# A change to a kernel

A Trainium2 kernel in Tile. Each change is traced through the code before it is run; then its result is given, and at the end why.

## The inputs

From the reference program:

~~~python
D_MODEL = 1024
BATCH = 1
SEQ = 1024
DEPTH = 1
EPS = 1e-6
CHUNK = 128
SSD_INNER = D_MODEL
SSD_HEADDIM = 64
SSD_HEADS = SSD_INNER // SSD_HEADDIM
SSD_GROUPS = 2
SSD_STATE = 128
SSD_CONV = 4
SSD_CONV_DIM = SSD_INNER + 2 * SSD_GROUPS * SSD_STATE
LRU_WIDTH = D_MODEL
LRU_BLOCKS = 4
LRU_BLOCK = LRU_WIDTH // LRU_BLOCKS
LRU_CONV = 4
LRU_C = 8.0
RET_HEADS = 4
RET_QK_DIM = D_MODEL // (2 * RET_HEADS)
RET_V_DIM = D_MODEL // RET_HEADS
RET_WIDTH = RET_HEADS * RET_V_DIM
ROPE_BASE = 10000.0
FFN_DIM = 3 * D_MODEL
FFN_CONV = 3
N_BRANCHES = 3
IN_SPLITS = (SSD_INNER, SSD_CONV_DIM, SSD_HEADS, LRU_WIDTH, LRU_WIDTH,
             RET_HEADS * RET_QK_DIM, RET_HEADS * RET_QK_DIM, RET_WIDTH, RET_WIDTH,
             N_BRANCHES * D_MODEL)
IN_PROJ_DIM = sum(IN_SPLITS)
kernel_name = 'hybrid_ssd_rglru_retention_gated_block'
~~~

The reference program's inputs, by name, type and shape:

~~~text
x: float32 [1, 1024, 1024]
norm_mix: float32 [1, 1024]
w_in: float32 [1, 1024, 10768]
ssd_conv_w: float32 [1, 4, 1536]
ssd_conv_b: float32 [1, 1536]
ssd_dt_bias: float32 [1, 16]
ssd_a_log: float32 [1, 16]
ssd_d: float32 [1, 16]
ssd_norm: float32 [1, 1024]
lru_conv_w: float32 [1, 4, 1024]
lru_conv_b: float32 [1, 1024]
lru_w_a: float32 [1, 4, 256, 256]
lru_b_a: float32 [1, 1024]
lru_w_i: float32 [1, 4, 256, 256]
lru_b_i: float32 [1, 1024]
lru_lambda: float32 [1, 1024]
w_branch: float32 [1, 3, 1024, 1024]
w_o: float32 [1, 1024, 1024]
norm_ffn: float32 [1, 1024]
ffn_w_in: float32 [1, 1024, 6144]
ffn_conv_w: float32 [1, 3, 3072]
ffn_conv_b: float32 [1, 3072]
ffn_w_out: float32 [1, 3072, 1024]
norm_final: float32 [1024]
~~~

## The kernel

This version passes the check below. Parts that the changes do not touch are left out, as marked.

~~~python
import heapq
import numpy as np
import concourse.bass as bass
import concourse.tile as tile
from concourse import mybir
F32 = mybir.dt.float32
F32R = mybir.dt.float32r
AF = mybir.ActivationFunctionType
ALU = mybir.AluOpType
PSUM = bass.MemoryType.PSUM
DRAM = bass.MemoryType.DRAM
P = 128
# ... lines 13 to 15 left out
H = 512
NF = 24
EPS = 1e-6
W = H + 4
O = 4
SLOTS = {
# ... lines 22 to 44 left out
class Plan:
# ... lines 46 to 48 left out
    def buf(self, name, tag, shape=(P, W), dt=F32):
        return Buf(name, tag, shape, dt)
    def op(self, engs, fn, r=(), w=(), prio=0.0, table=None):
        o = Op()
        o.engs, o.fn, o.prio, o.table = engs, fn, prio, table
# ... lines 54 to 83 left out
    def schedule(self, slots):
# ... lines 85 to 99 left out
        done = []
# ... lines 101 to 118 left out
        while events:
            t = heapq.heappop(events)
            while done and done[0][0] <= t:
                _, _, o = heapq.heappop(done)
# ... lines 123 to 138 left out
            for e in engines:
# ... lines 140 to 188 left out
                dur = o.engs[e]
# ... lines 190 to 203 left out
        return sorted(ops, key=lambda o: (o.start, o.idx))
def fap(ap, n):
    return ap
class K:
# ... lines 208 to 210 left out
        self.now = 0.0
        self.nconv = 0
    def act(self, out, in_, func=AF.Copy, r=(), w=(), n=H, prio=None, scale=None, bias=None):
        kw = {}
        dur = 0.093 + 0.000833 * n
        def fn(e):
            kw = {}
            if scale is not None:
                kw["scale"] = scale() if callable(scale) else scale
# ... lines 220 to 226 stand in the diff
        engs = {"DVE": d}
        if pool and not any(b.tag in PSUMS for b in list(r) + list(w)):
            engs["POOL"] = 0.15 + 0.0021 * n
        return self.pl.op(engs, fn, r, w, self.now if prio is None else prio)
    def gps(self, fn, r, w, n=H, prio=None):
        return self.pl.op({"POOL": 0.15 + 0.0021 * n}, fn, r, w, self.now if prio is None else prio)
    def pe(self, fn, dur, r, w, prio=None):
        return self.pl.op({"PE": dur}, fn, r, w, self.now if prio is None else prio)
    def dma(self, out, in_, r, w, kb=256, prio=None):
        self.pl.op({"DMA": max(0.46, kb / 360.0)}, lambda e: e.dma_start(out(), in_()), r, w,
                   self.now if prio is None else prio)
    def E(self, name, tag="E"):
        return self.pl.buf(name, tag)
    def R(self, name, tag, n=H):
        return self.pl.buf(name, tag, (P, n), F32R)
    def PS(self, name, tag="pc"):
        return self.pl.buf(name, tag, (P, H))
    def dram(self, name):
        b = self.pl.buf(name, None)
        b.t = self.dpool.tile([P, H], F32, name=name)
        return b
    def store(self, d, src, prio=None):
        self.dma(lambda: d.t, lambda: src.t[:, O:], [src], [d], prio=prio)
    def load(self, name, tag, d, prio=None):
        b = self.E(name, tag)
        self.dma(lambda: b.t[:, O:], lambda: d.t, [d], [b], prio=prio)
        return b
    def load_in(self, name, tag, ap, prio=None):
        b = self.E(name, tag)
        n = 1
        for s in ap.shape[1:]:
            n *= s
# ... lines 259 to 265 stand in the diff
        lead, step = self.SETS[name][1:3]
        def get(p, half, t, pr, again=False):
            key = p + 4 * half, t
            if not callable(raws):
                return raws[key[0]][t]
            if again or key not in raw:
                raw[key] = raws(*key, pr)
            return raw[key]
        def split(key, p, b, pr):
# ... lines 275 to 277 left out
            self.act(lambda: h.t, ap, r=[b], w=[h], prio=pr)
            self.vec(lambda e: e.tensor_tensor(l.t, ap(), h.t.bitcast(F32), ALU.subtract),
                     [b, h], [l], pool=True, prio=pr)
# ... lines 281 to 286 left out
        for m, key in enumerate(self.OPS):
            for n, p in enumerate(order):
                pr = t - lead + step * m + 0.6 * n
                x = lambda half, tok, again=False: get(p, half, tok, pr - self.RAW, again)
                if key == "T1":
                    t1 = sub(key, p, x(0, 1), x(0, 0), pr)
                    a, b = x(0, 0), x(1, 1)
                    self.vec(lambda e, a=a, b=b, t1=t1: e.tensor_tensor(
                        a.t[:, O:], b.t[:, O:], t1.t, ALU.subtract), [b, t1], [a], prio=pr)
                elif key == "T2":
                    split(key, p, x(0, 0), pr)
                elif key == "T3":
                    sub(key, p, x(1, 1), x(0, 1), pr)
                elif key == "T4":
                    sub(key, p, x(1, 0, True), x(0, 0), pr)
# ... lines 302 to 311 stand in the diff
            q.raw, q.sums, q.A, q.ps, q.e, q.done = {}, {}, {}, {}, {}, set()
        def load(q, t, strips):
            for s in strips:
                b = q.k.pl.buf(f"wr{s}_{q.name}{len(q.done)}", "WR", (P, KT * P))
                q.k.dma(lambda b=b: b.t, lambda s=s: q.src[:, s * KT * P : (s + 1) * KT * P], [], [b], kb=512,
                        prio=t - q.k.STRIP + 0.1 * s)
                q.raw[s] = b
            q.sums, q.A = {}, {}
        def block(q, key):
            b, h = q.raw[int(key[1]) - 1], int(key[2]) - 1
            return b, (lambda: b.t[:, h * H : (h + 1) * H])
        SUMS = {"S1": ("A21", "A22", ALU.add), "S2": ("S1", "A11", ALU.subtract),
                "S3": ("A11", "A21", ALU.subtract), "S4": ("A12", "S2", ALU.subtract)}
        def operand(q, key, t):
            if key[0] == "A":
                return q.block(key)
            if key not in q.sums:
# ... lines 329 to 332 left out
                elif key == "S1":
                    s = q.k.PS(f"{q.name}{key}_{len(q.done)}", "ch")
                else:
                    s = a if key == "S2" else b
                q.k.vec(lambda e: e.tensor_tensor(s.t, aap(), bap(), op), [a, b], [s], prio=t - 1.0)
                q.sums[key] = (s, lambda: s.t)
            return q.sums[key]
        def prep(q, prods, t, step):
            for n, j in enumerate(prods):
                key = q.k.PROD[j][0]
                pr = t + n * step - q.k.PREP
                b, ap = q.operand(key, pr)
                h = q.k.R(f"{q.name}{key}h", "AH")
                l = q.k.R(f"{q.name}{key}l", "AL")
                q.k.act(lambda h=h: h.t, ap, r=[b], w=[h], prio=pr)
# ... lines 348 to 361 stand in the diff
                ps = q.ps[bank]
                ah, al = q.A[j]
                for m, p in enumerate(q.order):
                    bh, bl = q.bset[bop, p]
                    def fn(e, m=m, p=p, bh=bh, bl=bl, ah=ah, al=al, ps=ps, start=start):
                        c = slice(p * P, (p + 1) * P)
                        kw = dict(skip_group_check=True)
# ... lines 369 to 396 stand in the diff
        mid = [j for j in self.ALL if j not in first and j not in late]
        prog = [(q, first, (0,)) for q in qs[:early]]
        prog += [(q, mid, (0, 1)) for q in qs[:early]]
        prog += [(q, [j for j in self.ALL if j not in late], (0, 1)) for q in qs[early:]]
        prog += [(q, late, (0, 1)) for q in qs if late]
        t = self.now
        for q, prods, strips in prog:
            step = paces[qs.index(q)] / 7
            q.load(t, strips)
            q.prep(prods, t, step)
            q.run(prods, t, step)
            t += step * len(prods)
        self.now = t
    def out_buf(self, name, buf, ap, ps, func=AF.Copy, tag="E"):
        o = self.E(f"o_{name}", tag) if ps else buf
        if ps or func != AF.Copy:
            self.act(lambda: o.t[:, O:], ap, func, r=[buf], w=[o])
        return o
    def use_func(self, dst, func=AF.Copy):
        def use(s, half, buf, ap, ps):
            d = dst(s, half)
            self.store(d, self.out_buf(d.name, buf, ap, ps, func))
        return use
    def conv(self, raw, halo, w, b, taps, name):
        cv = self.E(f"cv_{name}")
        if halo is None:
            self.vec(lambda e: e.memset(raw.t[:, O - 3 : O], 0.0), [], [raw], n=3, pool=True)
        else:
            self.vec(lambda e: e.tensor_copy(raw.t[:, O - 3 : O], halo()), [self.halo], [raw], n=3)
        self.act(lambda: cv.t[:, O:], lambda: raw.t[:, O:], AF.Identity, r=[raw], w=[cv],
                 scale=lambda: w(taps - 1), bias=b)
# ... lines 428 to 434 stand in the diff
        def use(s, half, buf, ap, ps):
            ch = chan(s)
            d = dst(s, half)
            raw = self.out_buf(d.name, buf, ap, ps)
            h0 = nq % 4 * 8 + s * 4
            hs = slice(h0, h0 + 3)
            cv = self.conv(raw, (lambda: self.halo.t[:, hs]) if half else None,
                           lambda k: w(ch, k), lambda: b(ch), taps, d.name)
            if not half:
                self.vec(lambda e: e.tensor_copy(self.halo.t[:, hs], raw.t[:, W - 3 :]), [raw], [self.halo], n=3)
            if func is not None:
                self.act(lambda: cv.t[:, O:], lambda: cv.t[:, O:], func, r=[cv], w=[cv])
            self.store(d, cv)
        return use
    def rstd(self, acc, n, name):
        ps = self.PS(f"ss_{name}")
        self.pe(lambda e: e.matmul(ps.t, self.c["ones"], acc.t[:, O:], start=True, stop=True), 0.86,
                [acc], [ps])
        self.act(lambda: acc.t[:, O:], lambda: ps.t, AF.Ln, r=[ps], w=[acc], scale=1.0 / n,
                 bias=lambda: self.c["eps"])
        self.act(lambda: acc.t[:, O:], lambda: acc.t[:, O:], AF.Exp, r=[acc], w=[acc], scale=-0.5)
    def sum_sq(self, ps, sqs, first, last):
        def fn(e):
# ... lines 458 to 462 left out
    def rstd_ps(self, ps, n, tmp):
        r = lambda: tmp.t[:, O : O + 4]
        self.act(r, lambda: ps.t[:, :4], AF.Sqrt, r=[ps], w=[tmp], n=4, scale=1.0 / n,
                 bias=lambda: self.c["eps"])
        self.vec(lambda e: e.reciprocal(r(), r()), [tmp], [tmp], dur=0.1)
# ... lines 468 to 470 left out
    def add_sq(self, acc, b, name, tag="L", tmp=None, pool=True):
        if acc.writer is None:
            self.act(lambda: acc.t[:, O:], lambda: b.t[:, O:], AF.Square, r=[b], w=[acc])
        else:
            sq = tmp or self.E(f"sq_{name}", tag)
            self.act(lambda: sq.t[:, O:], lambda: b.t[:, O:], AF.Square, r=[b], w=[sq])
            self.vec(lambda e: e.tensor_tensor(acc.t[:, O:], acc.t[:, O:], sq.t[:, O:], ALU.add),
                     [acc, sq], [acc], pool=pool)
# ... lines 479 to 485 stand in the diff
        op = 0.07 + 0.00105 * n
        def absx(e_):
            e, s, s2 = tmp()
            v.scalar_tensor_tensor(e, x(), -1.0, x(), ALU.mult, ALU.max)
        def head(e_):
            e, s, s2 = tmp()
            v.tensor_scalar(s, e, 2.0, None, ALU.add)
            v.reciprocal(s, s)
            v.tensor_tensor(s, s, e, ALU.mult)
            v.tensor_tensor(s2, s, s, ALU.mult)
            v.tensor_scalar(e, s2, 1.0 / 19, None, ALU.mult)
        def steps(ds):
            def fn(e_):
# ... lines 499 to 502 left out
        def tail(e_):
# ... lines 504 to 517 left out
    def load_consts(self):
# ... lines 519 to 541 left out
        self.Bdt = self.fixed("dt_", None)
        self.Bcc = self.fixed("cc_", None)
        self.Bcar = self.fixed("car_", None)
    def fixed(self, name, t):
        b = self.pl.buf(name, None)
# ... lines 547 to 549 left out
    def start(self):
        pl, c = self.pl, self.c
        x = [[None, None] for _ in range(KT)]
        acc = [self.E(f"acc_mix{t}", "K") for t in range(2)]
        self.now = -100.0
        wdt = pl.buf("wdt", "L", (P, KT * 16))
        self.dma(lambda: wdt.t, lambda: self.i["w_dt"], [], [wdt], kb=64)
# ... lines 557 to 562 stand in the diff
            for k in range(KT):
                self.now = self.START[0] + self.START[1] * t + 0.7 * k
                x[k][t] = self.load_in(f"x{k}_{t}", "C" if k % 4 < 3 else "E",
                                       self.i["xT"][k][:, t * H : (t + 1) * H])
                self.add_sq(acc[t], x[k][t], f"x{k}_{t}")
# ... lines 568 to 570 left out
            ps = self.PS(f"ss_mix{t}")
            self.now = -100.0 + self.START[2] * t
            self.sum_sq(ps, [acc[t]], True, True)
            self.rstd_ps(ps, D, acc[t])
            for k in range(KT):
                self.now = self.START[3] + self.START[4] * t + 0.7 * k
# ... lines 577 to 583 left out
        self.now = self.TDT
# ... lines 585 to 622 left out
        pr = self.PS("ps_acs")
        self.pe(lambda e: [e.transpose(pr.t[:, s * P : (s + 1) * P], tm.t[:, s * P : (s + 1) * P].bitcast(F32),
                                       c["ident"]) for s in range(4)], 0.4, [tm], [pr])
        self.Brow = self.R("acs_row", "HL")
        self.act(lambda: self.Brow.t, lambda: pr.t, r=[pr], w=[self.Brow])
        tmp2 = self.E("sp_tmp2", "L")
        g2 = lambda j: tmp2.t[:, O + j * 8 : O + j * 8 + 8]
# ... lines 630 to 634 left out
    def ssd(self, pd, zd, yd, p0, unit):
# ... lines 636 to 639 left out
        for g in range(2):
            car = self.E(f"car{g}", "C")
# ... lines 642 to 666 left out
    def ssd_pair(self, j, t, g, cm, btm, cbt, car, pd, zd, yd, acc, now):
# ... lines 668 to 671 left out
        self.now = now
# ... lines 673 to 676 left out
        xs = self.load(f"xs{nm}", "L", pd["xs", j, t])
# ... lines 678 to 680 left out
        xdt, xds = self.E(f"xdt{nm}", "C"), self.E(f"xds{nm}", "C")
# ... lines 682 to 687 left out
        pss = self.PS(f"ps_st{nm}")
        self.pe(lambda e: [e.matmul(pss.t[:, s * P : (s + 1) * P], at(btm, s), at(xds, s), start=True, stop=True)
                           for s in range(ns)], 0.22 * ns, [btm, xds], [pss])
        sv = self.E(f"sv{nm}", "C")
        carap = lambda: car.t[:, O + co : O + co + P]
        if t == 0:
            self.vec(lambda e: e.tensor_copy(at(sv, 1), pss.t[:, :P]), [pss], [sv], n=P)
        else:
            self.act(lambda: at(sv, 0), carap, r=[car], w=[sv], n=P)
        for s in range(1 if t == 0 else 0, ns):
            for hh in range(2):
                q = slice(hh * 64, hh * 64 + 64)
                last = t == 0 and s == 3
# ... lines 701 to 714 stand in the diff
            for s in range(4):
                self.act(lambda mt=mt, s=s: at(mt, s), lambda pa=pa, s=s: pa.t[:, s * P : (s + 1) * P], AF.Relu,
                         r=[pa, self.Bdt], w=[mt], n=P, scale=-1.0,
                         bias=lambda hh=hh, s=s: self.acs[:, 4 * t + s, h0 + hh, None])
            self.act(lambda mt=mt: mt.t[:, O:], lambda mt=mt: mt.t[:, O:], AF.Exp, r=[mt], w=[mt], scale=-1.0)
            self.vec(lambda e, mt=mt: e.tensor_tensor(mt.t[:, O:], mt.t[:, O:], cbt.t[:, O:], ALU.mult),
                     [mt, cbt], [mt], pool=True)
            m.append(mt)
        pso = self.PS(f"ps_of{nm}")
        s0 = 1 if t == 0 else 0
        self.pe(lambda e: [e.matmul(pso.t[:, s * P : (s + 1) * P], at(sv, s), at(cm, s), start=True, stop=True)
                           for s in range(s0, 4)], 0.22 * (4 - s0), [sv, cm], [pso])
        lo = s0 * P
        self.vec(lambda e: e.tensor_tensor(e_.t[:, O + lo :], pso.t[:, lo:], e_.t[:, O + lo :], ALU.mult),
                 [pso, e_], [e_])
        psy = self.PS(f"ps_y{nm}")
        def diag(e):
            for s in range(4):
                for hh in range(2):
# ... lines 734 to 740 stand in the diff
                 [xs, e_], [xs], pool=True)
        sz = self.load(f"sz{nm}", "L", zd[j, t])
        self.vec(lambda e: e.tensor_tensor(xs.t[:, O:], xs.t[:, O:], sz.t[:, O:], ALU.mult), [xs, sz], [xs],
                 pool=True)
        self.store(yd[j][t], xs)
        if j == 0:
            self.act(lambda: acc[t].t[:, O:], lambda: xs.t[:, O:], AF.Square, r=[xs], w=[acc[t]])
        else:
            self.act(lambda: sz.t[:, O:], lambda: xs.t[:, O:], AF.Square, r=[xs], w=[sz])
            self.vec(lambda e: e.tensor_tensor(acc[t].t[:, O:], acc[t].t[:, O:], sz.t[:, O:], ALU.add),
                     [acc[t], sz], [acc[t]], pool=True)
    def lru(self, xd, gd, yd, p0, unit):
        c = self.c
        n = 0
        for b in range(4):
            wts = []
            self.now = p0 + n * unit
            for e_ in range(2):
                j = 2 * b + e_
                raw = self.load_in(f"lw{j}", "L", self.i["w_lru"][j])
                wh, wl = self.R(f"lwh{j}", "C"), self.R(f"lwl{j}", "C")
# ... lines 762 to 765 left out
            for t in range(2):
                self.now = p0 + n * unit
                n += 1
                xb, xr = [], []
                for e_ in range(2):
# ... lines 771 to 776 left out
                    xr.append((h, l))
                for e_ in range(2):
                    self.lru_tile(2 * b + e_, t, wts[e_], xb[e_], xr, gd, yd)
    def lru_tile(self, j, t, wt, x, xr, gd, yd):
        c = self.c
        nm = f"{j}_{t}"
        wh, wl = wt
        ps = []
        for g in range(2):
            p_ = self.PS(f"ps_l{nm}{g}")
            def fn(e, g=g, p_=p_):
                for k in range(2):
                    s = slice((2 * g + k) * P, (2 * g + k + 1) * P)
                    h, l = xr[k]
# ... lines 791 to 797 stand in the diff
        self.act(lambda: tt.t[:, o], lambda: ps[0].t, AF.Sigmoid, r=[ps[0]], w=[tt],
                 bias=lambda: c["lru_b_a"][:, j : j + 1])
        self.act(lambda: ig.t[:, o], lambda: ps[1].t, AF.Sigmoid, r=[ps[1]], w=[ig],
                 bias=lambda: c["lru_b_i"][:, j : j + 1])
        self.act(lambda: q.t[:, o], lambda: tt.t[:, o], AF.Exp, r=[tt, self.Bcc], w=[q],
                 scale=lambda: self.cc[:, j : j + 1])
        self.act(lambda: tt.t[:, o], lambda: tt.t[:, o], AF.Tanh, r=[tt, self.Bcc], w=[tt],
                 scale=lambda: self.cc[:, j : j + 1])
        self.act(lambda: sq.t[:, o], lambda: q.t[:, o], AF.Square, r=[q], w=[sq])
        self.vec(lambda e: e.scalar_tensor_tensor(tt.t[:, o], sq.t[:, o], 1.0, tt.t[:, o], ALU.add, ALU.mult),
                 [sq, tt], [tt])
        self.act(lambda: tt.t[:, o], lambda: tt.t[:, o], AF.Sqrt, r=[tt], w=[tt], scale=-1.0)
        mul = lambda a, b_: self.vec(lambda e: e.tensor_tensor(a.t[:, o], a.t[:, o], b_.t[:, o], ALU.mult),
                                     [a, b_], [a], pool=True)
        mul(ig, x)
# ... lines 813 to 823 stand in the diff
    def ret(self, qd, kd, vd, sgd, yd, gl, p0, unit):
        n = 0
        for h in range(4):
            tbl = self.load_in(f"tbl{h}", "C", self.i["ret_tbl"][h])
            car = self.E(f"rcar{h}", "C")
            for t in range(2):
                self.now = p0 + n * unit
                n += 1
                self.ret_half(h, t, tbl, car, qd, kd, vd, sgd, yd, gl[h])
    def ret_half(self, h, t, tbl, car, qd, kd, vd, sgd, yd, gamma):
# ... lines 834 to 845 left out
        self.act(lambda ktm=ktm: ktm.t[:, o], lambda pt=pt: pt.t, r=[pt], w=[ktm],
                 scale=lambda h=h: c["k_dec"][:, h : h + 1])
# ... lines 848 to 852 left out
        self.vec(lambda e, sc=sc, psc=psc, tbl=tbl: e.tensor_tensor(
            c3(sc.t[:, o]), c3(psc.t), at(tbl, 0)[:, None, :].to_broadcast([P, 4, P]), ALU.mult),
            [psc, tbl], [sc])
        qx = self.E(f"qx{nm}", "C")
        self.vec(lambda e, qx=qx, q=q, tbl=tbl: e.tensor_tensor(
            c3(qx.t[:, o]), c3(q.t[:, o]), at(tbl, 1)[:, None, :].to_broadcast([P, 4, P]), ALU.mult),
            [q, tbl], [qx], pool=True)
# ... lines 860 to 868 left out
        for e_ in range(2):
# ... lines 870 to 879 left out
            for s in range(1 if t == 0 else 0, ns):
                last = t == 0 and s == 3
# ... lines 882 to 886 left out
        for e_ in range(2):
            py = self.PS(f"ps_ry{nm}{e_}")
            def fn(e, py=py, x=vt[e_], s_=st[e_], sc=sc, qx=qx, t=t):
# ... lines 890 to 900 left out
        for e_ in range(2):
            self.add_sq(acc, ys[e_], f"r{nm}", tag="L")
        self.rstd(acc, 256, f"ret{nm}")
        for e_ in range(2):
            sg = self.load(f"sg{nm}{e_}", "L", sgd[2 * h + e_, t])
            for a in (acc, sg):
                self.vec(lambda e, y=ys[e_], a=a: e.tensor_tensor(
                    y.t[:, o], y.t[:, o], a.t[:, o], ALU.mult), [ys[e_], a], [ys[e_]], pool=True)
            self.store(yd[2 * h + e_][t], ys[e_])
    def record(self, gl):
        i, c = self.i, self.c
        o = slice(O, W)
        dr = self.dram
        R4 = range(4)
# ... lines 915 to 923 stand in the diff
                return pd.setdefault((kind, base + s, half), self.dram(f"{kind}{base + s}_{half}"))
            return dst
        cw = lambda ch, k: c["ssd_conv_w"][:, ch * 4 + k : ch * 4 + k + 1]
# ... lines 927 to 960 stand in the diff
        yd = [[[dr(f"yd{b}_{k}_{t}") for t in range(2)] for k in range(KT)] for b in range(3)]
        rs = self.ssd(pd, sub("z"), yd[0], tssd + self.CORE[0], self.UNIT[0])
        self.ret(sub("q"), sub("k"), sub("v"), sub("g"), yd[2], gl, tret + self.CORE[1], self.UNIT[1])
        self.lru(sub("lx"), sub("ly"), yd[1], tlru + self.CORE[2], self.UNIT[2])
        self.now = tend
        md = None
        for nb, b in enumerate((0, 2, 1)):
            self.now = now = self.now + self.SETS[f"y{b}"][0]
            def raws(k, t, pr, b=b):
                x = self.load(f"yl{b}_{k}{t}", "C", yd[b][k][t], prio=pr)
                if b == 0:
                    self.act(lambda: x.t[:, o], lambda: x.t[:, o], r=[x], w=[x], prio=pr + 3.0,
                             scale=lambda: c["ssd_norm"][:, k : k + 1])
# ... lines 974 to 977 left out
            specs = []
            res = [[None, None] for _ in range(KT)]
            for j in R4:
                def use(s, half, buf, ap, ps, j=j, nb=nb, b=b, md=md, nd=nd, res=res):
                    k = j + 4 * s
                    g = self.load(f"gl{b}_{k}{half}", "L" if nb < 2 or j < 2 else "L", pd["gt", b, k, half],
                                  prio=self.now - self.XL)
                    if b == 0:
                        self.vec(lambda e: e.tensor_tensor(g.t[:, o], g.t[:, o], rs[half].t[:, o], ALU.mult),
                                 [g, rs[half]], [g], pool=True)
                    if ps:
                        out = self.E(f"m{b}_{k}{half}", self.rtag(j, 0) if nb == 2 else "E")
                    else:
                        out = buf
                    self.vec(lambda e: e.tensor_tensor(out.t[:, o], ap(), g.t[:, o], ALU.mult),
                             [buf, g], [out], pool=not ps)
                    if nb:
                        m = self.load(f"ml{b}_{k}{half}", "L", md[k, half], prio=self.now - self.XL)
                        self.vec(lambda e: e.tensor_tensor(out.t[:, o], out.t[:, o], m.t[:, o], ALU.add),
                                 [out, m], [out], pool=True)
                    if nb < 2:
                        nd[k, half] = dr(f"md{nb}_{k}{half}")
                        self.store(nd[k, half], out)
                    else:
                        res[k][half] = out
# ... lines 1003 to 1005 left out
        now = self.now + self.SETS["mg"][0]
        bset = self.build_set(res, R4, "mg", now)
        self.now = now
        acc = [self.E(f"acc_ffn{t}", "K") for t in range(2)]
        x2 = [[None, None] for _ in range(KT)]
        xd = {}
        specs = []
        for j in R4:
            def use(s, half, buf, ap, ps, j=j):
                k = j + 4 * s
                x = self.load_in(f"xx{k}{half}", "L", i["xT"][k][:, half * H : (half + 1) * H], prio=self.now - self.XL)
                out = self.E(f"x2_{k}{half}", self.rtag(j, 1)) if ps else buf
                self.vec(lambda e: e.tensor_tensor(out.t[:, o], ap(), x.t[:, o], ALU.add), [buf, x], [out],
                         pool=not ps)
                xd[k, half] = dr(f"xd{k}{half}")
                self.store(xd[k, half], out)
                self.add_sq(acc[half], out, f"f{k}{half}", tmp=x)
# ... lines 1023 to 1029 stand in the diff
            for k in range(KT):
                self.scale_by(x2[k][t], lambda k=k: c["norm_ffn"][:, k : k + 1], ps)
        now = self.now + self.SETS["h2"][0]
        bset = self.build_set(x2, R4, "h2", now)
        self.now = now
# ... lines 1035 to 1037 left out
        specs = []
        for f in range(NF):
            cvs = {}
            def use(s, half, buf, ap, ps, f=f, cvs=cvs):
                if s == 0:
                    raw = self.out_buf(f"fa{f}{half}", buf, ap, ps)
                    hs = slice(f % 4 * 8, f % 4 * 8 + 3)
                    cv = self.conv(raw, (lambda: self.halo.t[:, hs]) if half else None,
                                   lambda k: fw(f, k), lambda: fb(f), 3, f"fa{f}{half}")
                    if not half:
                        self.vec(lambda e: e.tensor_copy(self.halo.t[:, hs], raw.t[:, W - 3 :]), [raw],
                                 [self.halo], n=3)
# ... lines 1050 to 1056 stand in the diff
                             pool=True)
                    gd[f, half] = dr(f"g{f}{half}")
                    self.store(gd[f, half], a)
            specs.append((i["ffn_in"][f], f"ff{f}", use, "E"))
        self.quads(specs, bset, R4, [self.QT] * NF, self.SETS["h2"][3])
        acc = [self.E(f"acc_fin{t}", "K") for t in range(2)]
        x3 = [[None, None] for _ in range(KT)]
        for ch in range(3):
            now = self.now + self.SETS[f"g{ch}"][0]
            def raws(k, t, pr, ch=ch):
                return self.load(f"gl{ch}_{k}{t}", "C", gd[8 * ch + k, t], prio=pr)
# ... lines 1068 to 1070 left out
            specs = []
            for j in R4:
                def use(s, half, buf, ap, ps, j=j, ch=ch, xd=xd, nd=nd):
                    k = j + 4 * s
                    x = self.load(f"xl{ch}_{k}{half}", "L", xd[k, half], prio=self.now - self.XL)
                    out = self.E(f"x3_{ch}{k}{half}", self.rtag(j, 2) if ch == 2 else "E") if ps else buf
                    self.vec(lambda e: e.tensor_tensor(out.t[:, o], ap(), x.t[:, o], ALU.add), [buf, x], [out],
                             pool=not ps)
                    if ch < 2:
                        nd[k, half] = dr(f"xe{ch}{k}{half}")
                        self.store(nd[k, half], out)
                    else:
                        self.add_sq(acc[half], out, f"e{k}{half}", tmp=x, pool=j < 2)
                        x3[k][half] = out
# ... lines 1085 to 1091 stand in the diff
            gn = lambda k: c["norm_final"][:, k : k + 1]
            shared = self.SHARED[t]
            self.now += self.FINW
            for k in shared:
                b = x3[k][t]
                self.act(lambda b=b: b.t[:, o], lambda b=b: b.t[:, o], r=[b], w=[b], scale=lambda k=k: gn(k))
# ... lines 1098 to 1100 left out
            for k in shared + [k for k in range(KT) if k not in shared]:
                b = x3[k][t]
                if k in shared:
                    self.gps(lambda e, b=b, rsb=rsb: e.tensor_tensor(b.t[:, o], b.t[:, o], rsb.t[:, o], ALU.mult),
# ... lines 1105 to 1107 left out
                d = self.pl.buf(f"out{k}{t}", None)
                d.t = self.out[k][:, t * H : (t + 1) * H]
                self.store(d, b)
            self.now -= self.FINW
    RT = (2, 3, 2)
# ... lines 1113 to 1136 stand in the diff
        def use(s, half, buf, ap, ps):
            if half not in tabs:
                hc = slice(half * H, (half + 1) * H)
                tabs[half] = [self.load_in(f"{n}{h}{half}", "E", self.i[n][:, hc], prio=self.now - 10)
                              for n in ("cos", "sin")]
            cos, sin = tabs[half]
            b = self.out_buf(f"rot{h}{s}{half}", buf, ap, ps)
            t = self.E(f"rt{h}{s}{half}")
            for a, z in ((0, 64), (64, 0)):
                self.vec(lambda e, a=a, z=z: e.tensor_tensor(
                    t.t[a : a + 64, o], b.t[z : z + 64, o], sin.t[z : z + 64, o], ALU.mult), [b, sin], [t])
            self.vec(lambda e: e.tensor_tensor(b.t[:, o], b.t[:, o], cos.t[:, o], ALU.mult), [b, cos], [b],
                     pool=True)
            self.vec(lambda e: e.tensor_tensor(b.t[:, o], b.t[:, o], t.t[:, o], ALU.add), [b, t], [b], pool=True)
            d = pd["qk"[s], h, half] = self.dram(f"rot{'qk'[s]}{h}{half}")
            self.store(d, b)
        return use
# ... lines 1154 to 1158 left out
                tc.tile_pool(name="dram", bufs=1, space=DRAM) as dpool:
# ... lines 1160 to 1175 left out
def pairs():
    z0, xbc, dt, ly, lx, q, k, vv, rg, gt = np.cumsum([0, 1024, 1536, 16, 1024, 1024, 512, 512, 1024, 1024])
# ... lines 1178 to 1197 left out
    o["w_quads"] = strips(w, cols)
# ... lines 1199 to 1260 left out
~~~

## The check

Each version is built for the chip and then run in the instruction-level simulator with its race detector on. The run must end, and the outputs must be finite and agree with the reference within bounds. A version can fail by a data race, a semaphore race, a deadlock, NaN or inf, wrong values, a read of memory that it has not written, or a refusal by the build. The simulator fills memory that was never written with NaN and refuses most reads of bytes that still belong to an earlier tile. Tile gives a tile its slot at its first write; tiles of one tag take their slots in the order in which the code first writes them, while other ready work may be reordered; a deadlock over slots is found when the kernel is built. The race detector takes semaphore waits and drains, with what follows from them, as order. Queue order serves between TensorE's matmuls and transposes, except in the row-tile case below; on another engine it does not order a compute instruction's write after an earlier compute instruction's read, whatever the distance. It also counts as data races, when nothing orders them, two engines on one PSUM bank and 32-partition quadrant, reads included; two matmuls from different row tiles of one tiling mode into one bank and quadrant; and two Pool instructions in which different Q7 cores both read or both write the same 16 partitions, the cores being counted from each operand's start partition. A wait on an engine's compute instruction covers its earlier compute instructions. Most reads of SBUF or PSUM bytes last written under another tensor's name are refused, padding included.

## Change 1, to the kernel above

~~~diff
--- before.py
+++ after.py
@@ -220,7 +220,7 @@
             if bias is not None:
                 kw["bias"] = bias() if callable(bias) else bias
             e.activation(out(), in_(), func, **kw)
-        dur += 0.093 * ((scale is not None and callable(scale)) + (bias is not None))
+        dur += (0.093 if n > P else 0.025) * ((scale is not None and callable(scale)) + (bias is not None))
         return self.pl.op({"ACT": dur}, fn, r, w, self.now if prio is None else prio, TABLES.get(func))
     def vec(self, fn, r, w, n=H, prio=None, pool=False, fast=False, dur=None):
         d = dur if dur else 0.07 + (0.00055 if fast else 0.00105) * n
@@ -259,7 +259,7 @@
         assert n <= H
         self.dma(lambda: b.t[:, O : O + n], lambda: ap, [], [b], kb=n / 2, prio=prio)
         return b
-    OPS = ("B11", "B21", "T1", "T2", "T3", "T4", "B22")
+    OPS = ("B11", "B21", "T1", "T2", "T3", "B22", "T4")
     def build_set(self, raws, order, name, t):
         res = {}
         raw = {}
@@ -302,10 +302,10 @@
                 else:
                     split(key, p, x(int(key[1]) - 1, int(key[2]) - 1), pr)
         return res
-    QT = 84 * 0.2135
+    QT = 84 * 0.2322
     PROD = {1: ("A11", "B11", "x"), 6: ("S2", "T2", "y"), 2: ("A12", "B21", "x"), 7: ("S3", "T3", "y"),
             5: ("S1", "T1", "z"), 4: ("A22", "T4", "y"), 3: ("S4", "B22", "z")}
-    ALL = (1, 5, 6, 2, 7, 4, 3)
+    ALL = (1, 5, 6, 2, 7, 3, 4)
     class Quad:
         def __init__(q, k, src, bset, order, name, use, tag="E"):
             q.k, q.src, q.bset, q.order, q.name, q.use, q.tag = k, src, bset, order, name, use, tag
@@ -348,14 +348,18 @@
                 q.k.vec(lambda e, l=l, ap=ap, h=h: e.tensor_tensor(l.t, ap(), h.t.bitcast(F32), ALU.subtract),
                         [b, h], [l], pool=True, prio=pr)
                 q.A[j] = (h, l)
-        def comb(q, out, a, bank, pr):
-            ps = q.ps[bank]
-            q.k.vec(lambda e: e.tensor_tensor(out.t[:, O:], a.t[:, O:], ps.t, ALU.add), [a, ps], [out], prio=pr)
+        def copy(q, out, oap, a, aap, pr):
+            q.k.act(oap, aap, r=[a], w=[out], prio=pr)
         def run(q, prods, t, step):
             k = q.k
+            sb = lambda b: (lambda: b.t[:, O:])
+            pp = lambda b: (lambda: b.t)
             for n, j in enumerate(prods):
                 _, bop, bank = k.PROD[j]
                 pr, end = t + n * step, t + (n + 1) * step
+                if j == 6 and "y" not in q.ps:
+                    y = q.ps["y"] = k.PS(f"y_{q.name}", "pd")
+                    q.copy(y, pp(y), q.e[1], sb(q.e[1]), pr - 1.5)
                 start = bank not in q.ps
                 if start:
                     q.ps[bank] = k.PS(f"{bank}_{q.name}", "pd")
@@ -369,28 +373,36 @@
                         e.matmul(ps.t, ah.t[:, c], bh.t, start=(start and m == 0), stop=False, **kw)
                         e.matmul(ps.t, ah.t[:, c], bl.t, start=False, stop=False, **kw)
                         e.matmul(ps.t, al.t[:, c], bh.t, start=False, stop=(m == 3), **kw)
-                    k.pe(fn, 3 * 0.2145, [ah, al, bh, bl], [ps], prio=pr + 0.01 * m)
+                    k.pe(fn, 3 * 0.2322, [ah, al, bh, bl], [ps], prio=pr + 0.01 * m)
                 q.done.add(j)
                 k.now = end
-                sb = lambda j: (lambda b=q.e[j]: b.t[:, O:])
-                if j in (1, 6, 7):
-                    o = q.e[{1: 1, 6: 2, 7: 3}[j]] = k.E(f"e{j}_{q.name}", q.tag)
-                if j == 1:
-                    k.act(lambda o=o: o.t[:, O:], lambda ps=ps: ps.t, r=[ps], w=[o], prio=end)
+                if j == 1 and 6 not in prods:
+                    e1 = q.e[1] = k.E(f"e1_{q.name}")
+                    q.copy(e1, sb(e1), ps, pp(ps), end)
+                elif j == 5 and 1 in prods:
+                    y = q.ps["y"] = k.PS(f"y_{q.name}", "pd")
+                    q.copy(y, pp(y), q.ps["x"], pp(q.ps["x"]), pr)
                 elif j == 2:
-                    q.use(0, 0, ps, lambda ps=ps: ps.t, True)
-                elif j in (6, 7):
-                    q.comb(o, q.e[1], "y", end)
+                    q.use(0, 0, ps, pp(ps), True)
+                elif j == 6:
+                    e2 = q.e[2] = k.E(f"e6_{q.name}", q.tag)
+                    q.copy(e2, sb(e2), ps, pp(ps), end)
+                if j in (5, 7) and not {5, 7} <= q.done:
+                    e3 = q.e[3] = k.E(f"e{j}_{q.name}", q.tag)
+                    q.copy(e3, sb(e3), ps, pp(ps), end)
                 elif j == 4:
-                    q.comb(q.e[1], q.e[1], "y", end)
-                    q.use(1, 0, q.e[1], sb(1), False)
+                    q.use(1, 0, ps, pp(ps), True)
                 elif j == 3:
-                    q.comb(q.e[2], q.e[2], "z", end)
-                    q.use(0, 1, q.e[2], sb(2), False)
+                    e2 = q.e[2]
+                    k.vec(lambda e, e2=e2, ps=ps: e.tensor_tensor(e2.t[:, O:], e2.t[:, O:], ps.t, ALU.add),
+                          [e2, ps], [e2], prio=end)
+                    q.use(0, 1, e2, sb(e2), False)
                 if j in (5, 7) and {5, 7} <= q.done:
-                    q.comb(q.e[3], q.e[3], "z", end)
+                    e3 = q.e[3]
+                    k.vec(lambda e, e3=e3, ps=ps: e.tensor_tensor(e3.t[:, O:], e3.t[:, O:], ps.t, ALU.add),
+                          [e3, ps], [e3], prio=end)
                 if j in (4, 5, 7) and {4, 5, 7} <= q.done:
-                    q.use(1, 1, q.e[3], sb(3), False)
+                    q.use(1, 1, q.e[3], sb(q.e[3]), False)
     def quads(self, specs, bset, order, paces, early, defer=False):
         qs = [self.Quad(self, w, bset, order, name, use, tag) for w, name, use, tag in specs]
         first, late = (1, 2), (5, 3) if defer else ()
@@ -428,7 +440,7 @@
         for s in range(1, taps):
             self.vec(lambda e, s=s: e.scalar_tensor_tensor(
                 cv.t[:, O:], raw.t[:, O - s : W - s], w(taps - 1 - s), cv.t[:, O:], ALU.mult, ALU.add),
-                [raw, cv], [cv])
+                [raw, cv], [cv], dur=0.66)
         return cv
     def use_conv(self, dst, chan, w, b, taps, func, after=None):
         nq = self.nconv = self.nconv + 1
@@ -479,7 +491,7 @@
     def scale_by(self, b, g, r):
         rap = lambda: r.t if r.tag == "pc" else r.t[:, O:]
         self.vec(lambda e: e.scalar_tensor_tensor(b.t[:, O:], b.t[:, O:], g(), rap(), ALU.mult, ALU.mult),
-                 [b, r], [b])
+                 [b, r], [b], dur=0.66)
     def softplus(self, out, w, x, tmp, n):
         v = self.nc.vector
         bufs = [b for b in w]
@@ -557,6 +569,12 @@
         self.vec(lambda e: e.tensor_tensor(
             wdt.t.rearrange("p (k h) -> p k h", h=16), wdt.t.rearrange("p (k h) -> p k h", h=16),
             c["norm_mix"][:, :, None].to_broadcast([P, KT, 16]), ALU.mult), [wdt], [wdt], n=128)
+        zero = self.E("zero", "L")
+        self.vec(lambda e: e.memset(zero.t[:, :H], 0.0), [], [zero])
+        half16 = lambda n: zero.t[:, : H // 2].bitcast(mybir.dt.bfloat16)[:, :n]
+        for n in range(SLOTS["pd"]):
+            b = self.PS(f"prime{n}", "pd")
+            self.pe(lambda e, b=b: e.matmul(b.t, half16(P), half16(H), start=True, stop=True), 0.43, [zero], [b])
         dtc = []
         for t in range(2):
             pdt = self.PS(f"ps_dt{t}", "pd")
@@ -701,14 +719,14 @@
                 self.vec(lambda e, s=s, hh=hh, q=q, last=last: e.scalar_tensor_tensor(
                     (carap() if last else at(sv, s + 1))[:, q], at(sv, s)[:, q],
                     self.dec[:, 4 * t + s, h0 + hh, None], pss.t[:, s * P : (s + 1) * P][:, q],
-                    ALU.mult, ALU.add), [sv, pss, self.Bdt], [car] if last else [sv], n=64)
+                    ALU.mult, ALU.add), [sv, pss, self.Bdt], [car] if last else [sv], dur=0.19)
         e_ = self.E(f"e{nm}", "C")
         m = []
         for hh in range(2):
             pa = self.PS(f"ps_a{nm}{hh}")
             self.pe(lambda e, pa=pa, hh=hh: e.matmul(
                 pa.t, self.sel[:, 16 * t + h0 + hh, None].to_broadcast([P, P]), self.Brow.t,
-                start=True, stop=True), 0.2135, [self.Brow], [pa])
+                start=True, stop=True), 0.2322, [self.Brow], [pa])
             q = slice(hh * 64, hh * 64 + 64)
             self.act(lambda q=q, pa=pa: e_.t[q, O:], lambda q=q, pa=pa: pa.t[q, :], AF.Exp, r=[pa], w=[e_])
             mt = self.E(f"mt{nm}{hh}", "C")
@@ -734,7 +752,7 @@
                     q = O + s * P + hh * 64
                     e.matmul(psy.t[hh * 64 : hh * 64 + 64, s * P : (s + 1) * P], xdt.t[:, q : q + 64],
                              at(m[hh], s), start=True, stop=True)
-        self.pe(diag, 1.2, [xdt] + m, [psy])
+        self.pe(diag, 1.1, [xdt] + m, [psy])
         self.vec(lambda e: e.scalar_tensor_tensor(xs.t[:, O:], xs.t[:, O:], c["ssd_d"][:, j : j + 1], psy.t,
                                                   ALU.mult, ALU.add), [xs, psy], [xs])
         self.vec(lambda e: e.tensor_tensor(xs.t[:, O + lo :], xs.t[:, O + lo :], e_.t[:, O + lo :], ALU.add),
@@ -791,7 +809,7 @@
                     e.matmul(p_.t, wh.t[:, s], h.t, start=(k == 0), stop=False)
                     e.matmul(p_.t, wh.t[:, s], l.t, start=False, stop=False)
                     e.matmul(p_.t, wl.t[:, s], h.t, start=False, stop=(k == 1))
-            self.pe(fn, 6 * 0.2135, [wh, wl] + [a for b in xr for a in b], [p_])
+            self.pe(fn, 6 * 0.2322, [wh, wl] + [a for b in xr for a in b], [p_])
             ps.append(p_)
         tt, q, sq, ig = (self.E(f"{n}{nm}", g) for n, g in (("lt", "C"), ("lq", "C"), ("ls", "C"), ("li", "L")))
         o = slice(O, W)
@@ -813,11 +831,11 @@
         mul(ig, tt)
         if t == 0:
             self.vec(lambda e: e.tensor_tensor_scan(tt.t[:, o], q.t[:, o], ig.t[:, o], 0.0, ALU.mult, ALU.add),
-                     [q, ig], [tt])
+                     [q, ig], [tt], dur=1.15)
             self.vec(lambda e: e.tensor_copy(self.lcar[:, j : j + 1], tt.t[:, W - 1 :]), [tt], [self.Bcar], n=1)
         else:
             self.vec(lambda e: e.tensor_tensor_scan(tt.t[:, o], q.t[:, o], ig.t[:, o], self.lcar[:, j : j + 1],
-                                                    ALU.mult, ALU.add), [q, ig, self.Bcar], [tt])
+                                                    ALU.mult, ALU.add), [q, ig, self.Bcar], [tt], dur=1.15)
         gl = self.load(f"lg{nm}", "L", gd[j, t])
         mul(tt, gl)
         self.store(yd[j][t], tt)
@@ -915,9 +933,6 @@
         bset = self.start()
         pd = {}
         self.now = 0.0
-        wq = iter(range(100))
-        src = lambda: i["w_quads"][next(wq)]
-        F1, F2 = self.PACE
         order1 = range(4)
         def named(kind, base):
             def dst(s, half):
@@ -927,34 +942,40 @@
         cb = lambda ch: c["ssd_conv_b"][:, ch : ch + 1]
         lw = lambda ch, k: c["lru_conv_w"][:, ch * 4 + k : ch * 4 + k + 1]
         lb = lambda ch: c["lru_conv_b"][:, ch : ch + 1]
-        specs, paces, tnow = [], [], [0.0]
-        def q(name, use, pace):
-            specs.append((src(), name, use, "E"))
-            paces.append(pace)
-            tnow[0] += pace
+        uses = {}
         for j in R4:
-            q(f"z{j}", self.use_func(named("z", 2 * j), AF.Silu), F1)
-        q("B", self.use_conv(named("B", 0), lambda s: 8 + s, cw, cb, 4, AF.Silu), F1)
-        q("C", self.use_conv(named("C", 0), lambda s: 10 + s, cw, cb, 4, AF.Silu), F1)
+            uses["z", j] = self.use_func(named("z", 2 * j), AF.Silu)
+        uses["B", 0] = self.use_conv(named("B", 0), lambda s: 8 + s, cw, cb, 4, AF.Silu)
+        uses["C", 0] = self.use_conv(named("C", 0), lambda s: 10 + s, cw, cb, 4, AF.Silu)
         for j in R4:
-            q(f"xs{j}", self.use_conv(named("xs", 2 * j), lambda s, j=j: 2 * j + s, cw, cb, 4, AF.Silu), F1)
-        tssd = tnow[0]
+            uses["xs", j] = self.use_conv(named("xs", 2 * j), lambda s, j=j: 2 * j + s, cw, cb, 4, AF.Silu)
         for j in R4:
-            q(f"lx{j}", self.use_conv(named("lx", 2 * j), lambda s, j=j: 2 * j + s, lw, lb, 4, None), F2)
+            uses["lx", j] = self.use_conv(named("lx", 2 * j), lambda s, j=j: 2 * j + s, lw, lb, 4, None)
         for h in R4:
-            q(f"qk{h}", self.use_rot(pd, h), F2)
+            uses["qk", h] = self.use_rot(pd, h)
         for j in R4:
-            q(f"v{j}", self.use_func(named("v", 2 * j)), F2)
-        tret = tnow[0]
+            uses["v", j] = self.use_func(named("v", 2 * j))
         for j in R4:
-            q(f"g{j}", self.use_func(named("g", 2 * j), AF.Silu), F2)
+            uses["g", j] = self.use_func(named("g", 2 * j), AF.Silu)
         for j in R4:
-            q(f"ly{j}", self.use_func(named("ly", 2 * j), AF.Gelu_apprx_tanh), F2)
-        tlru = tnow[0]
+            uses["ly", j] = self.use_func(named("ly", 2 * j), AF.Gelu_apprx_tanh)
         for b in range(3):
             for j in R4:
-                q(f"gt{b}{j}", self.use_func(lambda s, half, b=b, j=j: pd.setdefault(
-                    ("gt", b, j + 4 * s, half), self.dram(f"gt{b}_{j + 4 * s}_{half}")), AF.Sigmoid), F2)
+                uses[f"gt{b}", j] = self.use_func(lambda s, half, b=b, j=j: pd.setdefault(
+                    ("gt", b, j + 4 * s, half), self.dram(f"gt{b}_{j + 4 * s}_{half}")), AF.Sigmoid)
+        index = {key: n for n, key in enumerate(uses)}
+        order = [(kind, j) for kind, js in self.ORDER for j in js]
+        assert sorted(order) == sorted(uses)
+        specs, paces, tend_of = [], [], {}
+        tnow = 0.0
+        for kind, j in order:
+            specs.append((i["w_quads"][index[kind, j]], f"{kind}{j}", uses[kind, j], "E"))
+            paces.append(self.PACES.get(kind, self.PACE))
+            tnow += paces[-1]
+            tend_of[kind] = tnow
+        tssd = max(tend_of[x] for x in ("z", "B", "C", "xs"))
+        tret = max(tend_of[x] for x in ("qk", "v", "g"))
+        tlru = max(tend_of[x] for x in ("lx", "ly"))
         self.quads(specs, bset, order1, paces, self.SETS["h"][3])
         tend = self.now
         sub = lambda kind: {(j, t): pd[kind, j, t] for kk, j, t in [k for k in pd if k[0] == kind]}
@@ -1023,7 +1044,9 @@
                 x2[k][half] = out
             specs.append((i["w_o"][j], f"wo{j}", use, self.rtag(j, 1)))
         self.quads(specs, bset, R4, [self.QT] * 4, self.SETS["mg"][3], defer=True)
+        tail = self.now
         for t in range(2):
+            self.now = tail - (self.LATE[0] if t == 0 else 0.0)
             ps = self.PS(f"ss_ffn{t}")
             self.sum_sq(ps, [acc[t]], True, True)
             self.rstd_ps(ps, D, acc[t])
@@ -1050,7 +1073,7 @@
                     self.act(lambda: cv.t[:, o], lambda: cv.t[:, o], AF.Gelu_apprx_tanh, r=[cv], w=[cv])
                     cvs[half] = (cv, cv)
                 else:
-                    cvs[half, 1] = buf
+                    cvs[half, 1] = self.out_buf(f"fu{f}{half}", buf, ap, ps)
                 if half in cvs and (half, 1) in cvs:
                     a, u = cvs[half][0], cvs[half, 1]
                     self.vec(lambda e: e.tensor_tensor(a.t[:, o], a.t[:, o], u.t[:, o], ALU.mult), [a, u], [a],
@@ -1085,7 +1108,9 @@
                 specs.append((i["ffn_out"][ch, j], f"fo{ch}{j}", use, self.rtag(j, 2) if ch == 2 else "E"))
             self.quads(specs, bset, R4, [self.QT] * 4, self.SETS[f"g{ch}"][3], defer=ch == 2)
             xd = nd
+        tail = self.now
         for t in range(2):
+            self.now = tail - (self.LATE[1] if t == 0 else 0.0)
             ps = self.PS(f"ss_fin{t}")
             self.sum_sq(ps, [acc[t]], True, True)
             self.rstd_ps(ps, D, acc[t])
@@ -1113,24 +1138,28 @@
     SHARED, FINW = ([], [0, 1]), 20.0
     def rtag(self, j, n):
         return "C" if j < self.RT[n] else "E"
-    PREP, RAW, STRIP = 14.0, 3.0, 9.0
+    PREP, RAW, STRIP = 14.0, 3.1, 7.0
     SETS = {
-        "h": (24.0, 2.5, 8.0, 4),
+        "h": (21.5, -2.9, 7.1, 4),
         "y0": (42.0, 0.0, 2.5, 5),
-        "y2": (-9.0, -5.0, 9.0, 6),
-        "y1": (-6.0, -10.0, 5.0, 3),
-        "mg": (15.0, 12.5, 8.5, 9),
-        "h2": (19.0, 10.0, 5.5, 2),
-        "g0": (51.0, 10.0, 7.0, 3),
-        "g1": (67.0, 10.0, 12.0, 7),
-        "g2": (-8.0, 15.0, 4.5, 20),
+        "y2": (-9.0, 4.3, 9.0, 5),
+        "y1": (-1.4, -22.6, 5.0, 4),
+        "mg": (31.1, 24.7, 8.3, 9),
+        "h2": (9.9, 8.8, 4.8, 2),
+        "g0": (51.0, 10.0, 8.1, 3),
+        "g1": (67.0, 10.0, 7.5, 9),
+        "g2": (-1.3, 15.0, 4.4, 20),
     }
-    START = (-93.0, 43.0, 49.0, 9.0, -13.0)
+    START = (-93.0, 57.4, 49.0, 9.0, -14.4)
     XL = 9.0
-    CORE = (20.0, -65.0, 20.0)
+    LATE = (0.0, 22.2)
+    CORE = (20.0, -48.9, 20.0)
     TDT = 66.0
-    PACE = (22.5, 25.0)
-    UNIT = (18.0, 22.0, 25.0)
+    PACE, PACES = 24.72, dict(z=22.5, B=22.5, C=22.5, xs=22.5)
+    A4 = (0, 1, 2, 3)
+    ORDER = (("z", A4), ("B", (0,)), ("C", (0,)), ("xs", A4), ("lx", A4), ("qk", A4), ("v", A4), ("g", A4),
+             ("ly", A4), ("gt0", A4), ("gt1", A4), ("gt2", A4))
+    UNIT = (18.6, 22.0, 25.0)
     def use_rot(self, pd, h):
         tabs = {}
         o = slice(O, W)
~~~

### Trace

1. The hunks in order.
 - `act`: model time only.
 - `OPS`: B22 moves before T4. `ALL`: 3 moves before 4. `QT` is a pace.
 - `Quad`: `comb` goes and `copy` (ACT) comes. Bank y (tag "pd") is now seeded by ACT with product 1, and product 4 goes to `use` straight from PSUM.
 - `conv`, `scale_by`, scans, the `n=64` op and the matmul times: `dur` values only.
 - `start`: an SBUF tile `zero` (tag "L") and one priming matmul per pd slot.
 - `record`: quads are listed by `ORDER` and `index`; `tail`/`LATE` shift priorities.
 - FFN: `cvs[half, 1]` becomes an SBUF copy.
 - Constants: `RAW`, `STRIP`, `SETS`, `START`, `LATE`, `CORE`, `PACE`, `PACES`, `UNIT`.

2. Algebra of a plain quad, `ALL = (1, 5, 6, 2, 7, 3, 4)`.
 - j=1: x starts, holding P1. 6 is in `prods`, so e1 is not made.
 - j=5: z starts, holding P5. `1 in prods`, so y is allocated and copied from x while x still holds only P1. The second `if` then makes e3 = P5.
 - j=6: y = P1+P6, copied to e2.
 - j=2: x = P1+P2, `use(0, 0)`.
 - j=7: y = P1+P6+P7. {5,7} are done, so e3 += y.
 - j=3: z = P5+P3; e2 += z; `use(0, 1)`.
 - j=4: y += P4, `use(1, 0, ps, ..., True)`; then `use(1, 1)` with e3.
 The old code formed e1+y, e2+z and e3+z, the same four sums.

3. Early quads, first run (1, 2): `j == 1 and 6 not in prods` copies x into e1 before P2 lands in x, the copy being recorded before j=2's matmuls. Middle run (5, 6, 7, 3, 4): at j=6 "y" is absent, so it is seeded from `q.e[1]`. `start = bank not in q.ps` is evaluated after that and gives False. Step 2's sums follow.

4. Deferred quads: middle (6, 7, 4), late (5, 3). j=7 makes e3 = y, and j=4 hands y out. Late j=5 finds {5,7} done and adds z = P5 to e3, then calls `use(1, 1)`; j=3 adds P5+P3 to e2. Can a deferred quad that is not early reach j=6 without e1? It would run (1, 6, 2, 7, 4) and meet a KeyError. The printed deferred calls are mg (early 9, four specs) and g2 (early 20, four specs). The y calls are left out, but their early counts are 5, 5 and 4 for four specs, so every quad there is early.

5. Does the matmul add to the seed? The Trainium skill's PSUM page says ACT writes leave the has_written bits alone, and a matmul without `first_mm` adds only where the bit is set. So every column and quadrant of a pd bank must be set when y takes it. The priming matmuls write 512 columns from 128 stationary columns, all four quadrants. Each x and z starts over 128×512 and leaves every bit set; each y matmul is equally full. These tiles therefore always leave the bank ready for a later y.

6. The exception could be `ps_dt{t}`, also tag "pd", whose matmuls are left out. A 16-row output over 512 columns would clear and reset quadrant 0 alone, leaving all bits set. An output of 16 columns with `first_mm` would leave the remaining columns clear. Even then, the first pd tiles listed for the quads are four x's (early = 4), each restarting its bank in full, and next comes z. With up to five slots used in rotation, both dt banks are restarted before a y. The slot count and the dt matmul are unseen, and the scheduler sorts by start, so this stays the one open risk, not a finding.

7. Priming operands. `zero.t[:, :H]` is memset in fp32 on 512 columns; `zero.t[:, : H // 2].bitcast(bfloat16)` gives 512 bf16 elements inside those bytes, under the same name. Moving 512, stationary 128, output one 2 KiB bank: legal. The `[zero]` read list orders it after the memset.

8. Order around y. ACT writes y and PE adds: a write after a write, held by Tile's dependency on the tile. The e2 copy reads y before j=7 writes it: the read is recorded first, so the matmul waits on it. The seed reads x and writes another bank, and j=2's matmul waits for that read. No two engines are left unordered on one bank. ACT writes fp32 to PSUM, which is allowed, and `skip_group_check=True` remains for the missing start.

9. Live pd tiles: x, z and y of one quad, as before. e1 no longer lives through the quad; the out tile made for (1, 0) replaces it under `rtag` in wo, fo with `ch == 2` and the last y set, or "E" elsewhere. `SLOTS` is not in the diff. No new circular need shows.

10. `use(1, 0)` now gets a PSUM buffer. `use_func`, `use_conv` and `use_rot` go through `out_buf`, which copies it to an E tile. The y, wo and fo uses create `out` when `ps` is true and set `pool=not ps`, so Pool never sees PSUM, and each vector op has one PSUM input. In the FFN, the product `a * u` is `pool=True`, and `out_buf` has made u an SBUF tile first.

11. In-place sums: S2 overwrites S1, and S4 overwrites S2. Prep order 5, 6, 7, 3, 4 consumes S1 at 5 and S2 at 6, before 3; A22 at 4 is not the S4 target by `s = a if key == "S2" else b`. In `build_set`, B22 reads (1,1), while T4 reads (1,0) again and (0,0); they share nothing.

12. `record`: `uses` is filled as z×4, B, C, xs, lx, qk, v, g, ly, gt, the order in which the old `wq` counted, so `index` picks the same weights. `ORDER` covers every key, and the assert holds. `use_conv` is called in the same sequence, so halo columns stay. `tail` restores `self.now` at t=1.

13. Weighing: the algebra closes in all three run forms, and the new PSUM accesses are ordered by tile dependencies. The riskiest access is the accumulation onto the ACT seed in y, covered by the priming matmul `e.matmul(b.t, half16(P), half16(H), start=True, stop=True)` and by the full-bank x and z starts. The unseen dt matmul and slot order leave some chance of wrong values. The forecast is a pass.

Verdict before the run: it passes the check (chance of passing: 77 in 100).

### Result

The version passed the check. It also gave the right result on a Trainium2 chip.

## Why change 1 passed

A near version read memory that it had not written, or went out of bounds:

~~~text
RuntimeError: Attempt to read data for sbuf tensor halo_82 (id: 17) accessed memory that's uninitialized
~~~

From that version to this one (the hunks that bear on the fault; 3 others are left out):

~~~diff
--- before.py
+++ after.py
@@ -403,5 +402,6 @@
                     k.vec(lambda e, e3=e3, ps=ps: e.tensor_tensor(e3.t[:, O:], e3.t[:, O:], ps.t, ALU.add),
                           [e3, ps], [e3], prio=end)
-                    q.use(1, 1, e3, sb(e3), False)
+                if j in (4, 5, 7) and {4, 5, 7} <= q.done:
+                    q.use(1, 1, q.e[3], sb(q.e[3]), False)
     def quads(self, specs, bset, order, paces, early, defer=False):
         qs = [self.Quad(self, w, bset, order, name, use, tag) for w, name, use, tag in specs]
~~~

The near version broke at the call order of `use(1, 0)` and `use(1, 1)`. With half 0, `use_conv` copies `raw.t[:, W - 3 :]` into `self.halo.t[:, hs]`; with half 1, `conv` copies those columns back. So `use(1, 0)` must be recorded first.

In `ALL = (1, 5, 6, 2, 7, 3, 4)`, e3 is complete at product 7, but `use(1, 0)` is called only at product 4. The line `if j in (4, 5, 7) and {4, 5, 7} <= q.done:` holds `use(1, 1)` back until after it, since the `elif j == 4` branch stands earlier in the same trip.

The near version called `q.use(1, 1, e3, sb(e3), False)` inside the `{5, 7}` test, at product 7. Its message names `halo_82` as uninitialized. The first such read is likely quad B, the first convolution, with s = 1: nq = 1 gives columns 12 to 14, which nothing has written yet. The rule comes from the code's halo carry; the message confirms it.

The other risk is y seeded by ACT. The Trainium skill's PSUM page says ACT leaves `has_written` alone, so the bits must already be set. The matmul per `range(SLOTS["pd"])` and the full-width x and z starts set them. No run shown here with the ACT seed omits that priming.

The trace in hindsight. Steps 2 to 5 decided it: the sums in all run forms, and the bits under the ACT seed. Step 2 has the right call order, `use(1, 0)` then `use(1, 1)`, but never ties it to the halo that half 1 reads; step 12 checks only the halo column numbering. So the risk that broke the near version was passed over without its reason.

Step 6 rested on the left-out dt matmul and slot count; the pass settles that doubt for this version in the simulator, and the chip run also gave right values. Step 4 took the early counts from `SETS` without the left-out y calls, and step 11 relied on the left-out body of `sub`.

To carry over. When a change reorders products or moves the calls that consume them, check state carried between calls, such as a halo written by half 0 and read by half 1, besides each product's own sum.
